# Uneven 320/256 row split for the phase-1 GEMM tiles and their evacuations

A Trainium2 kernel in Tile, reviewed for correctness before it was run.

## The reference

~~~python
import jax, jax.numpy as jnp
from jax import lax
import numpy as np
D_MODEL = 2048
BATCH = 1
SEQ = 512
DEPTH = 1
DEC_BATCH = 8
DEC_SEQ = 8
PAST_LEN = 2048
PAGE_SIZE = 128
N_HEADS = 8
HEAD_DIM = 128
ATT_WIDTH = N_HEADS * HEAD_DIM
CONV_WIDTH = D_MODEL - ATT_WIDTH
CONV_K = 31
D_FF = 4 * D_MODEL
PLE_DIM = 256
Q_BLOCK = 128
EPS = 1e-6
IN_WIDTH = 3 * ATT_WIDTH + N_HEADS + 2 * CONV_WIDTH
FORGET_BIAS_MIN = 3.0
FORGET_BIAS_MAX = 10.0
kernel_name = 'fox_conformer_hybrid_step'
def rms_norm(x, g):
    xf = x.astype(jnp.float32)
    y = xf * lax.rsqrt(jnp.mean(xf * xf, axis=-1, keepdims=True) + EPS)
    return (y * g.astype(jnp.float32)).astype(x.dtype)
def layer_norm(x, g, b):
    xf = x.astype(jnp.float32)
    mu = jnp.mean(xf, axis=-1, keepdims=True)
    xc = xf - mu
    y = xc * lax.rsqrt(jnp.mean(xc * xc, axis=-1, keepdims=True) + EPS)
    return (y * g.astype(jnp.float32) + b.astype(jnp.float32)).astype(x.dtype)
def mixer_inputs(x, g_mix, w_in, b_f):
    h = rms_norm(x, g_mix) @ w_in
    B, L = x.shape[0], x.shape[1]
    q, k, v, f_logit, c_in = jnp.split(
        h, [ATT_WIDTH, 2 * ATT_WIDTH, 3 * ATT_WIDTH, 3 * ATT_WIDTH + N_HEADS], axis=-1)
    q = q.reshape(B, L, N_HEADS, HEAD_DIM)
    k = k.reshape(B, L, N_HEADS, HEAD_DIM)
    v = v.reshape(B, L, N_HEADS, HEAD_DIM)
    logf = jax.nn.log_sigmoid((f_logit + b_f).astype(jnp.float32))
    u = c_in[..., :CONV_WIDTH] * jax.nn.sigmoid(c_in[..., CONV_WIDTH:])
    return q, k, v, logf, u
def fox_attention_prompt(q, k, v, logf):
    B, L = q.shape[0], q.shape[1]
    scale = HEAD_DIM ** -0.5
    c = jnp.cumsum(logf, axis=1).transpose(0, 2, 1)
    kpos = jnp.arange(L)
    def block(i):
        start = i * Q_BLOCK
        qs = lax.dynamic_slice_in_dim(q, start, Q_BLOCK, axis=1)
        cq = lax.dynamic_slice_in_dim(c, start, Q_BLOCK, axis=2)
        s = jnp.einsum('bqhd,bkhd->bhqk', qs, k).astype(jnp.float32) * scale
        s = s + cq[..., :, None] - c[..., None, :]
        qpos = start + jnp.arange(Q_BLOCK)
        s = jnp.where(kpos[None, :] <= qpos[:, None], s, -jnp.inf)
        p = jax.nn.softmax(s, axis=-1).astype(v.dtype)
        return jnp.einsum('bhqk,bkhd->bqhd', p, v)
    out = lax.map(block, jnp.arange(L // Q_BLOCK))
    return out.transpose(1, 0, 2, 3, 4).reshape(B, L, N_HEADS, HEAD_DIM)
def fox_attention_sample(q, k_new, v_new, logf_new, k_past, v_past, logf_past):
    T = q.shape[1]
    P = k_past.shape[1]
    scale = HEAD_DIM ** -0.5
    lp = logf_past.astype(jnp.float32)
    r_past = (lax.cumsum(lp, axis=1, reverse=True) - lp).transpose(0, 2, 1)
    cn = jnp.cumsum(logf_new, axis=1).transpose(0, 2, 1)
    s_past = jnp.einsum('bqhd,bkhd->bhqk', q, k_past).astype(jnp.float32) * scale
    s_past = s_past + cn[..., :, None] + r_past[..., None, :]
    s_new = jnp.einsum('bqhd,bkhd->bhqk', q, k_new).astype(jnp.float32) * scale
    s_new = s_new + cn[..., :, None] - cn[..., None, :]
    causal = jnp.arange(T)[None, :] <= jnp.arange(T)[:, None]
    s_new = jnp.where(causal, s_new, -jnp.inf)
    p = jax.nn.softmax(jnp.concatenate([s_past, s_new], axis=-1), axis=-1).astype(v_new.dtype)
    return (jnp.einsum('bhqk,bkhd->bqhd', p[..., :P], v_past)
            + jnp.einsum('bhqk,bkhd->bqhd', p[..., P:], v_new))
def conv_heads(u_ext, conv_w, conv_b, ln_g, ln_b):
    y = lax.conv_general_dilated(
        u_ext, conv_w[:, None, :], window_strides=(1,), padding='VALID',
        dimension_numbers=('NWC', 'WIO', 'NWC'), feature_group_count=CONV_WIDTH)
    y = layer_norm(y + conv_b, ln_g, ln_b)
    return jax.nn.silu(y)
def finish_layer(x, attn, conv_y, pe, g_attn_out, w_out, g_mlp, w_up, w_down, g_ple, w_ple, w_ple_gate):
    B, L = x.shape[0], x.shape[1]
    attn = rms_norm(attn, g_attn_out.reshape(N_HEADS, HEAD_DIM)).reshape(B, L, ATT_WIDTH)
    x = x + jnp.concatenate([attn, conv_y], axis=-1) @ w_out
    hid = jnp.square(jax.nn.relu(rms_norm(x, g_mlp) @ w_up))
    x = x + hid @ w_down
    gate = jax.nn.sigmoid(rms_norm(x, g_ple) @ w_ple_gate)
    return x + (pe @ w_ple) * gate
def setup_inputs(seed: int = 0) -> dict:
    key = jax.random.key(seed)
    ks = jax.random.split(key, 32)
    n_pages = PAST_LEN // PAGE_SIZE
    n_used = DEC_BATCH * n_pages
    n_phys = (5 * n_used + 3) // 4
    f32 = jnp.float32
    nrm = lambda k, shape, s: (jax.random.normal(k, shape, f32) * s).astype(f32)
    perm = jax.random.permutation(ks[0], n_phys)[:n_used]
    page_table = perm.reshape(DEC_BATCH, n_pages).astype(jnp.int32)
    bias_base = jnp.linspace(FORGET_BIAS_MIN, FORGET_BIAS_MAX, N_HEADS, dtype=f32)
    cache_logf = jax.nn.log_sigmoid(
        bias_base + 0.5 * jax.random.normal(ks[5], (DEPTH, n_phys, PAGE_SIZE, N_HEADS), f32))
    return {
        'x_prompt': nrm(ks[1], (BATCH, SEQ, D_MODEL), 1.0),
        'x_sample': nrm(ks[2], (DEC_BATCH, DEC_SEQ, D_MODEL), 1.0),
        'cache_k': nrm(ks[3], (DEPTH, n_phys, PAGE_SIZE, N_HEADS, HEAD_DIM), 1.0),
        'cache_v': nrm(ks[4], (DEPTH, n_phys, PAGE_SIZE, N_HEADS, HEAD_DIM), 1.0),
        'cache_logf': cache_logf.astype(f32),
        'state_conv': nrm(ks[6], (DEPTH, DEC_BATCH, CONV_K - 1, CONV_WIDTH), 0.5),
        'page_table': page_table,
        'p_prompt': nrm(ks[7], (DEPTH, BATCH, SEQ, PLE_DIM), 1.0),
        'p_sample': nrm(ks[8], (DEPTH, DEC_BATCH, DEC_SEQ, PLE_DIM), 1.0),
        'w_in': nrm(ks[9], (DEPTH, D_MODEL, IN_WIDTH), D_MODEL ** -0.5),
        'b_f': bias_base[None, :] + nrm(ks[10], (DEPTH, N_HEADS), 0.2),
        'conv_w': nrm(ks[11], (DEPTH, CONV_K, CONV_WIDTH), CONV_K ** -0.5),
        'conv_b': nrm(ks[12], (DEPTH, CONV_WIDTH), 0.01),
        'conv_ln_g': 1.0 + nrm(ks[13], (DEPTH, CONV_WIDTH), 0.1),
        'conv_ln_b': nrm(ks[14], (DEPTH, CONV_WIDTH), 0.01),
        'g_attn_out': 1.0 + nrm(ks[15], (DEPTH, ATT_WIDTH), 0.1),
        'w_out': nrm(ks[16], (DEPTH, D_MODEL, D_MODEL), D_MODEL ** -0.5),
        'g_mix': 1.0 + nrm(ks[17], (DEPTH, D_MODEL), 0.1),
        'g_mlp': 1.0 + nrm(ks[18], (DEPTH, D_MODEL), 0.1),
        'w_up': nrm(ks[19], (DEPTH, D_MODEL, D_FF), D_MODEL ** -0.5),
        'w_down': nrm(ks[20], (DEPTH, D_FF, D_MODEL), D_FF ** -0.5),
        'g_ple': 1.0 + nrm(ks[21], (DEPTH, D_MODEL), 0.1),
        'w_ple': nrm(ks[22], (DEPTH, PLE_DIM, D_MODEL), PLE_DIM ** -0.5),
        'w_ple_gate': nrm(ks[23], (DEPTH, D_MODEL, D_MODEL), D_MODEL ** -0.5),
        'g_final': 1.0 + nrm(ks[24], (D_MODEL,), 0.1),
    }
def reference(x_prompt, x_sample, cache_k, cache_v, cache_logf, state_conv, page_table,
              p_prompt, p_sample, w_in, b_f, conv_w, conv_b, conv_ln_g, conv_ln_b,
              g_attn_out, w_out, g_mix, g_mlp, w_up, w_down, g_ple, w_ple, w_ple_gate, g_final):
    dec_b, n_pages = page_table.shape
    page = cache_k.shape[2]
    past = n_pages * page
    xp, xs = x_prompt, x_sample
    kp, vp, lfp, cvp = [], [], [], []
    ksm, vsm, lfs, cvs = [], [], [], []
    for l in range(DEPTH):
        post = (g_attn_out[l], w_out[l], g_mlp[l], w_up[l], w_down[l], g_ple[l], w_ple[l], w_ple_gate[l])
        q, k, v, logf, u = mixer_inputs(xp, g_mix[l], w_in[l], b_f[l])
        attn = fox_attention_prompt(q, k, v, logf)
        u_ext = jnp.concatenate([jnp.zeros((u.shape[0], CONV_K - 1, CONV_WIDTH), u.dtype), u], axis=1)
        cy = conv_heads(u_ext, conv_w[l], conv_b[l], conv_ln_g[l], conv_ln_b[l])
        xp = finish_layer(xp, attn, cy, p_prompt[l], *post)
        kp.append(k); vp.append(v); lfp.append(logf); cvp.append(u_ext[:, -(CONV_K - 1):])
        q, k, v, logf, u = mixer_inputs(xs, g_mix[l], w_in[l], b_f[l])
        k_past = cache_k[l][page_table].reshape(dec_b, past, N_HEADS, HEAD_DIM)
        v_past = cache_v[l][page_table].reshape(dec_b, past, N_HEADS, HEAD_DIM)
        lf_past = cache_logf[l][page_table].reshape(dec_b, past, N_HEADS)
        attn = fox_attention_sample(q, k, v, logf, k_past, v_past, lf_past)
        u_ext = jnp.concatenate([state_conv[l].astype(u.dtype), u], axis=1)
        cy = conv_heads(u_ext, conv_w[l], conv_b[l], conv_ln_g[l], conv_ln_b[l])
        xs = finish_layer(xs, attn, cy, p_sample[l], *post)
        ksm.append(k); vsm.append(v); lfs.append(logf); cvs.append(u_ext[:, -(CONV_K - 1):])
    y_prompt = rms_norm(xp, g_final)
    y_sample = rms_norm(xs, g_final)
    return (y_prompt, y_sample,
            jnp.stack(kp), jnp.stack(vp), jnp.stack(lfp), jnp.stack(cvp),
            jnp.stack(ksm), jnp.stack(vsm), jnp.stack(lfs), jnp.stack(cvs))
_drawn_inputs = setup_inputs
def setup_inputs(seed=0):
    import zlib
    import numpy as np
    out = dict(_drawn_inputs(seed))
    spreads = {}
    factors = {'conv_b': 8.0, 'conv_ln_b': 8.0, 'g_ple': 4.895}
    for name, (base, spread) in spreads.items():
        noise = np.random.default_rng([zlib.crc32(name.encode()), seed]).standard_normal(out[name].shape)
        drawn = base * np.exp(spread * noise) if base else spread * noise
        out[name] = __import__('jax').numpy.asarray(drawn.astype(out[name].dtype))
    for name, factor in factors.items():
        out[name] = (out[name] * factor).astype(out[name].dtype)
    return out
~~~

## The kernel before

This version passed the check below.

Parts that the change does not touch are left out, as marked.

~~~python
from collections import deque
from contextlib import ExitStack
import numpy as np
import concourse.bass as bass
import concourse.tile as tile
from concourse import mybir
F32 = mybir.dt.float32
F32R = mybir.dt.float32r
I32 = mybir.dt.int32
AF = mybir.ActivationFunctionType
ALU = mybir.AluOpType
AX = mybir.AxisListType
PSUM = bass.MemoryType.PSUM
DRAM = bass.MemoryType.DRAM
NR = 576
NPR = 512
HR = 288
KT = 16
NH = 8
NB = 8
NPG = 16
EPS = 1e-6
SCALE = 128.0 ** -0.5
NEG = -1.0e30
DEC_RATE = 0.485
DOWN_FIRST = (3, 3, 3, 4, 5, 6, 7, 8)
DOWN_PART = 7
RING = 8
OUT_ORDER = (0, 1, 4, 5, 6, 7, 2, 3)
C_ID, C_SELH, C_UM, C_CM, C_BM = 0, 128, 256, 272, 280
C_KEEP = 288
C_TRIU, C_SLOW, C_MASK = 288, 416, 544
C_SELG = 672
# ... lines 34 to 36 left out
C_TRIS = C_M128 + 2
C_T2 = C_TRIS + 32
C_END = C_T2 + 64
# ... lines 40 to 79 left out
class WStream:
    AHEAD, RAW = 2, 4
# ... lines 82 to 84 left out
    def dma(self, n):
        while self.sent < min(n, len(self.srcs)):
            t = self.pool.tile([128, 4, 128], F32, name="wraw", tag="wraw", bufs=self.RAW)
# ... lines 88 to 90 left out
    def high(self, c):
        if c >= len(self.srcs) or c in self.hl:
            return
        self.dma(c + self.RAW)
        hi = self.pool.tile([128, 4, 128], F32R, name="whi", tag="whi", bufs=3)
        lo = self.pool.tile([128, 4, 128], F32R, name="wlo", tag="wlo", bufs=3)
        self.nc.scalar.activation(hi, self.raw[c], AF.Copy)
        self.hl[c] = hi, lo
    def low(self):
# ... lines 100 to 111 left out
class Kern:
    def __init__(self, tc, a):
        self.tc, self.nc, self.a = tc, tc.nc, a
    def split_hi(self, out, in_, **kw):
        self.nc.scalar.activation(out, in_, AF.Copy, **kw)
    def split_lo(self, out, in_, hi):
        self.nc.vector.tensor_tensor(out, in_, f(hi), ALU.subtract)
# ... lines 119 to 121 left out
    def rsqrt_steps(self, pool, out, ms, shape, tag, t=None):
        nc = self.nc
        if t is None:
            t = pool.tile(shape, F32, name=f"rq{tag}", tag=f"rq{tag}")
# ... lines 126 to 133 left out
    def row_rsqrt(self, ps, pool, dg, acc, out, n):
# ... lines 135 to 139 left out
        ms, rs, t = (pool.tile([128, 5], F32, name=x, tag=x) for x in ("rrm", "rrs", "rrt"))
# ... lines 141 to 145 left out
        for o, m in ((0, 512), (512, 64)):
            yield
            nc.tensor.matmul(pt[:, :m], self.ones, dg[:, o:o + m], start=True, stop=True)
            nc.scalar.activation(out[:, o:o + m], pt[:, :m], AF.Copy)
    def half_rsqrt(self, pt, dg, n, out):
        nc = self.nc
        ms, rs, t = (self.aux.tile([128, 3], F32, name=x, tag=x) for x in ("hrm", "hrs", "hrt"))
# ... lines 153 to 159 left out
        yield o
    def row_sums(self, pt, x, first, last):
        for i in range(3):
            self.nc.tensor.matmul(pt[:96, 2 * i:2 * i + 2], x[:, 96 * i:96 * i + 96], self.ones[:, :2], start=first, stop=last and (first or i == 2))
    heads = keys = 0
    draining = False
    later = []
    def build(self):
        tc, nc, a = self.tc, self.nc, self.a
        with ExitStack() as top:
            dram = top.enter_context(tc.tile_pool(name="dram", bufs=1, space=DRAM))
            self.am = [dram.tile([128, 2, NR], F32, name=f"am{j}") for j in range(8)]
            self.ypre = [dram.tile([128, NR], F32, name=f"ypre{j}") for j in range(8)]
            self.pl = [dram.tile([128, 2, NR], F32, name=f"pl{j}") for j in range(8)]
            self.x1 = [dram.tile([128, 2, NR], F32, name=f"x1_{j}") for j in range(8)]
            self.x2 = [dram.tile([128, 2, NR], F32, name=f"x2_{j}") for j in range(8)]
            self.up_in = [dram.tile([128, 7, HR], F32, name=f"ui{j}") for j in range(8)]
            self.qd = [dram.tile([128, NPR], F32, name=f"qd{j}") for j in range(8)]
            self.oc = [dram.tile([128, 8, 128], F32, name=f"oc{j}") for j in range(2)]
            self.down_in = [dram.tile([128, 7, HR], F32, name=f"di{j}") for j in range(32)]
            cst = top.enter_context(tc.tile_pool(name="cst", bufs=1))
            self.ones = cst.tile([128, 128], F32, name="ones")
            nc.gpsimd.memset(self.ones, 1.0)
            self.es2 = top.enter_context(ExitStack())
            self.vecs = cst.tile([128, 4, KT], F32, name="vecs")
            nc.sync.dma_start(self.vecs, a["vecs"])
            self.ident = cst.tile([128, 128], F32, name="ident")
            self.g_mix, self.g_mlp, self.g_ple, self.g_fin = (self.vecs[:, i, :] for i in range(4))
            ENG = mybir.EngineType
# ... lines 189 to 191 left out
    def phase1(self):
        tc, nc, a = self.tc, self.nc, self.a
        es, pes, mes = ExitStack(), ExitStack(), ExitStack()
        P = lambda name, bufs, **k: es.enter_context(tc.tile_pool(name=name, bufs=bufs, **k))
        Q = lambda name, bufs: pes.enter_context(tc.tile_pool(name=name, bufs=bufs, space=PSUM))
        c1, sm = P("c1", 1), P("sm", 2)
        wes, xs, st, des = ExitStack(), ExitStack(), ExitStack(), ExitStack()
        xp = xs.enter_context(tc.tile_pool(name="xp", bufs=1, side="right"))
        w1 = wes.enter_context(tc.tile_pool(name="w1", bufs=3, side="right"))
        stp = self.stp = st.enter_context(tc.tile_pool(name="stp", bufs=1, reuse_waits="tile"))
        xqp = st.enter_context(tc.tile_pool(name="xq", bufs=1, reuse_waits="tile"))
        ps_, pt_, po_, pu = Q("ps", 2), Q("pt", 1), Q("po", 1), Q("pu", 2)
        self.c1, self.w1, self.sm = c1, w1, sm
        S_ = lambda: ps_.tile([128, 512], F32, name="S", tag="S")
        T_ = lambda: pt_.tile([128, 512], F32, name="T", tag="T")
        O_ = lambda: po_.tile([128, 512], F32, name="O", tag="O")
        U_ = lambda: pu.tile([128, 2, 512], F32, name="U", tag="U")
        self.S_, self.T_, self.O_, self.U_ = S_, T_, O_, U_
        wt = lambda t: [a["w_main"][t][:, j:j + 4, :] for j in range(0, KT, 4)]
        order = [("q", 4), ("q", 5), ("q", 6), ("q", 7), ("k", 0), ("v", 0), ("k", 1), ("v", 1)]
        order = [x for c, q in enumerate(order) for x in (("c", c), q)]
        order += [(n, h) for h in range(2, 8) for n in "kv"]
        place = {"q": 0, "k": 8, "v": 16}
# ... lines 215 to 221 left out
        self.xh, self.xl = zip(*((xp.tile([128, 2, NR], F32R, name=f"xh{j}"), xp.tile([128, 2, NR], F32R, name=f"xl{j}"))
                                 for j in range(8)))
        rb = self.rb = c1.tile([128, NR], F32, name="rb")
        raw = [xqp.tile([128, 2, NR], F32, name=f"xraw{j}") for j in range(8)]
# ... lines 226 to 232 left out
        warm = c1.tile([128, 1], F32, name="warm")
        nc.scalar.activation(warm, self.ones[:, :1], AF.Copy)
        self.ws.high(0)
        idle = O_()
        for _ in range(18):
            nc.tensor.matmul(idle[:, :128], self.ones, self.ones, start=True, stop=True)
        idx = stp.tile([128, 1], I32, name="idx")
        nc.sync.dma_start(idx, a["page_table"].rearrange("b p -> (b p)")[:, None])
        nc.sync.dma_start(self.ident, a["cpack"][:, :128])
        ck = c1.tile([128, C_KEEP - 128], F32, name="ck")
# ... lines 243 to 245 left out
        wf = stp.tile([128, KT, 8], F32, name="wf")
        nc.sync.dma_start(wf, a["w_f"])
        cs = stp.tile([128, C_END - C_KEEP], F32, name="cs")
        nc.sync.dma_start(cs, a["cpack"][:, C_KEEP:])
        self.cp = Shift(cs, C_KEEP)
        pti = self.pti = c1.tile([1, 128], I32, name="pti")
        nc.sync.dma_start(pti, a["page_table"].rearrange("b p -> (b p)")[None, :])
        bfb = c1.tile([128, 8], F32, name="bfb")
        nc.sync.dma_start(bfb, a["b_f"].broadcast_to([128, 8]))
        cv = self.cv = c1.tile([128, 8, 34], F32, name="cv")
        nc.sync.dma_start(cv, a["convp"])
        gat = self.gat = c1.tile([128, 8], F32, name="gat")
# ... lines 258 to 260 left out
        us = [U_(), U_()]
        first = self.gemm_pair(us)
        def square(j):
            nc.scalar.activation(raw[j], raw[j], AF.Square)
            if j:
                nc.vector.tensor_tensor(raw[0], raw[0], raw[j], ALU.add)
        for j in range(8):
            for i in range(2):
                g = self.g_mix[:, 2 * j + i:2 * j + i + 1]
                self.split_hi(self.xh[j][:, i, :], raw[j][:, i, :], scale=g)
                nc.vector.scalar_tensor_tensor(self.xl[j][:, i, :], raw[j][:, i, :], g, f(self.xh[j][:, i, :]),
                                               ALU.mult, ALU.subtract)
                if j == 0 and i == 0:
                    self.ws.low()
            next(first)
            if j >= 4:
                square(j - 4)
        self.q_s = c1.tile([128, 8, 88], F32, name="q_s")
        nc.gpsimd.memset(self.q_s[:, :, 64:], 0.0)
        self.k_s = c1.tile([128, 8, 64], F32, name="k_s")
        self.v_s = c1.tile([64, 8, 128], F32, name="v_s")
        self.att_s = c1.tile([128, 8, 64], F32, name="att_s")
        self.ysum = c1.tile([128, NR], F32, name="ysum")
        self.mlu = c1.tile([128, 2, 16], F32, name="mlu")
        self.PTs = []
        for i in range(2):
            t = c1.tile([128, 152], F32, name=f"PTs{i}")
            nc.gpsimd.memset(t[:, 128:], 0.0)
            self.PTs.append(t)
        self.PTm = c1.tile([64, 4, 56], F32, name="PTm")
        nc.gpsimd.memset(self.PTm, 0.0)
        self.cb = c1.tile([128, 512], F32R, name="cb")
        nc.gpsimd.memset(f(self.cb), 0.0)
        side, att, fq = deque(), deque(), deque()
        D = {"credit": 0.0, "half": 0, "dec": None, "mid": None}
# ... lines 296 to 303 left out
        def half():
# ... lines 305 to 316 left out
            if D["credit"] >= 1.0:
                D["credit"] -= 1.0
                if next(D["dec"], self) is self and D["mid"] is None:
                    des.close()
                    D["mid"] = mes.enter_context(tc.tile_pool(name="mid", bufs=2, reuse_waits="tile"))
# ... lines 322 to 326 left out
        def norm():
# ... lines 328 to 335 left out
            yield
            rr = self.row_rsqrt(S_, sm, raw[3][:, 0, :], acc, rb, 2048.0)
            next(rr)
            next(fp)
            yield
            for _ in rr:
                yield
            for h in range(3):
                self.evac_q(h, l0[h], l0[h])
            yield from fp
        def late(u, t):
            nc.scalar.activation(t.rearrange("p (a b) -> p a b", a=2), u[:, :, :HR], AF.Copy)
            return t
        cb, heads = {}, {}
        l0 = [late(us[h], raw[1][:, h, :]) for h in range(2)]
        att.append(norm())
        fq.append(past)
        run(self.gemm_tile(lambda u: l0.append(late(u, raw[2][:, 0, :]))))
# ... lines 354 to 360 left out
        self.dec = des.enter_context(tc.tile_pool(name="dec", bufs=1, reuse_waits="tile"))
        dec = D["dec"] = self.decode()
        next(dec)
        for kind, i in order:
# ... lines 365 to 372 left out
            if kind == "k":
                hb = heads[i] = {"q": self.hd.tile([128, NR], F32, name="q", tag="q", bufs=2)}
                nc.gpsimd.dma_start(hb["q"][:, :NPR], self.qd[i])
            if kind == "q":
                t = hd.tile([128, NR], F32, name="q", tag="q", bufs=2)
# ... lines 378 to 404 left out
        next(rows)
        first = self.gemm_tile(self.out_evac)
        for _ in range(6):
            next(first)
        for _ in rows:
            pass
        mes.close()
        es.close()
        self.outproj(first)
        pes.close()
        wes.close()
        xs.close()
    def mm6(self, u, wh, wl, xh, xl, first, last):
        for n, (w, x) in enumerate(((wh, xh), (wh, xl), (wl, xh))):
            for r in range(2):
                self.nc.tensor.matmul(u[:, r, :HR], w, x[:, r * HR:(r + 1) * HR],
                                      start=first and n == 0, stop=last and n == 2)
    def chunk(self, u, c, k0, k1):
        hi, lo = c
        for k in range(k0, k1):
            kt, i = k // 2, k % 2
            self.mm6(u, hi[:, k % 4, :], lo[:, k % 4, :], self.xh[kt][:, i, :], self.xl[kt][:, i, :], k == 0, k == KT - 1)
    def gemm_tile(self, evac):
# ... lines 428 to 445 left out
    def f_proj(self, wf, bfb):
        nc, a, c1, sm, cp = self.nc, self.a, self.c1, self.stp, self.cp
        wfr = sm.tile([128, KT, 16], F32R, name="wfr")
# ... lines 449 to 452 left out
        for kt in range(KT):
            for n, x in enumerate((self.xh, self.xl)):
                for r in range(2):
                    nc.tensor.matmul(u[:16, r, :HR], wfr[:, kt, :], x[kt // 2][:, kt % 2, r * HR:(r + 1) * HR],
                                     start=(kt == 0 and n == 0), stop=(kt == KT - 1 and n == 1))
        yield
        fT = sm.tile([16, NR], F32, name="fT")
        nc.vector.tensor_tensor(fT.rearrange("p (a b) -> p a b", a=2), u[:16, :, :HR],
                                self.rb[:16, :].rearrange("p (a b) -> p a b", a=2), ALU.mult)
        yield
        t = self.T_()
# ... lines 464 to 466 left out
        fn = sm.tile([128, 5, 16], F32, name="fn")
# ... lines 468 to 470 left out
        z = sm.tile([128, 5, 8], F32, name="z")
# ... lines 472 to 474 left out
        e = sm.tile([128, 5, 8], F32, name="e_")
        s = sm.tile([128, 5, 8], F32, name="s_")
        s2 = sm.tile([128, 5, 8], F32, name="s2_")
        pz = sm.tile([128, 5, 8], F32, name="pz_")
# ... lines 479 to 492 left out
        lf = c1.tile([128, 5, 8], F32, name="lf")
# ... lines 494 to 496 left out
        ld = sm.tile([128, 4, 2, 8], F32, name="ld")
        for i in range(2):
            nc.vector.tensor_copy(ld[:, :, i, :], lf[:, :4, :])
        LB = sm.tile([64, 8, 8], F32, name="LB")
# ... lines 501 to 503 left out
        LD = sm.tile([64, 2, 8, 2, 4], F32, name="LD")
# ... lines 505 to 515 left out
        cn = c1.tile([128, 4, 8], F32, name="cn")
# ... lines 517 to 529 left out
        self.cns = c1.tile([128, 16], F32, name="cns")
# ... lines 531 to 533 left out
        self.Rn = c1.tile([128, 64], F32R, name="Rn")
        self.hilo_rows(sm, self.Rn, t[:, :64], 128, 64, -1.0, cp[:, C_M128:C_M128 + 1], cp[:, C_M128 + 1:C_M128 + 2])
        own = sm.tile([128, 8], F32, name="own")
# ... lines 537 to 539 left out
    def hilo_rows(self, pool, out, src, p, n, sign, mh, ml):
        nc = self.nc
        v = pool.tile([128, 512], F32, name="hr_v", tag="hr_v")
        h = pool.tile([128, 512], F32R, name="hr_h", tag="hr_h")
        nc.scalar.activation(v[:p, :n], src, AF.Copy, scale=sign)
        nc.vector.tensor_copy(h[:p, :n], v[:p, :n])
        nc.vector.tensor_tensor(v[:p, :n], v[:p, :n], f(h[:p, :n]), ALU.subtract)
        nc.vector.tensor_scalar(v[:p, :n], v[:p, :n], ml, None, ALU.mult)
        nc.vector.scalar_tensor_tensor(out, f(h[:p, :n]), mh, v[:p, :n], ALU.mult, ALU.add)
    def past_bias(self, idx):
        tc, nc, a, c1, cp = self.tc, self.nc, self.a, self.c1, self.cp
        self.R = c1.tile([128, 2048], F32R, name="R")
        pb = self.stp
        lfg = pb.tile([128, 1024], F32, name="lfg")
# ... lines 554 to 556 left out
        L = pb.tile([128, NPG, 128], F32, name="L")
# ... lines 558 to 568 left out
        suf = pb.tile([128, NPG, 128], F32, name="suf")
# ... lines 570 to 584 left out
    def small_operands(self):
        nc, c1, cp = self.nc, self.c1, self.cp
        self.identR = c1.tile([128, 128], F32R, name="identR")
        nc.gpsimd.tensor_copy(self.identR, self.ident)
        self.maskR = c1.tile([128, 128], F32R, name="maskR")
        nc.gpsimd.tensor_copy(self.maskR, cp[:, C_MASK:C_MASK + 128])
        self.sel16R = c1.tile([128, 8], F32R, name="sel16R")
        nc.gpsimd.tensor_copy(self.sel16R, cp[:, C_SEL16:C_SEL16 + 8])
        self.selG = c1.tile([128, 2, 128], F32R, name="selG")
        nc.gpsimd.tensor_copy(self.selG.rearrange("p a b -> p (a b)"), cp[:, C_SELG:C_SELG + 256])
    def evac_kv(self, u, nm, h, hb):
        nc, a = self.nc, self.a
        t = self.hd.tile([128, NR], F32, name=nm, tag=nm, bufs=2 if nm != "v" else 1)
        tv, rv = t.rearrange("p (a b) -> p a b", a=2), self.rb.rearrange("p (a b) -> p a b", a=2)
        nc.vector.tensor_tensor(tv, u[:, :, :HR], rv, ALU.mult)
        if nm == "k":
            nc.gpsimd.tensor_copy(self.k_s[:, h, :], t[:, NPR:])
            self.keys += 1
        nc.gpsimd.dma_start(a["o_k" if nm == "k" else "o_v"][:, h, :], t)
        hb[nm] = t
    def evac_q(self, h, t, u):
        nc = self.nc
        two = lambda t: t if len(t.shape) == 3 else t.rearrange("p (a b) -> p a b", a=2)
        nc.vector.scalar_tensor_tensor(two(t), two(u)[:, :, :HR], SCALE, two(self.rb), ALU.mult, ALU.mult)
        nc.gpsimd.tensor_copy(self.q_s[:, h, :64], t[:, NPR:])
        nc.gpsimd.dma_start(self.qd[h], t[:, :NPR])
    def flush_later(self):
        for fn in self.later:
            fn()
        self.later = []
    def prompt_head(self, h, hb):
        nc, hd, sm = self.nc, self.hd, self.sm
        q, k = hb["q"], hb["k"]
        o = hd.tile([128, 4, 128], F32, name="o", tag="o")
        l4 = sm.tile([128, 4], F32, name="l4", tag="l4")
        ss = sm.tile([128, 4], F32, name="ss", tag="ss")
        ps, pTs = {}, {}
        def scores(qt):
# ... lines 623 to 628 left out
            p = ps[qt] = hd.tile([128, 512], F32, name="p", tag="p", bufs=2)
            mx = sm.tile([128, 1], F32, name="mx", tag="mx")
# ... lines 631 to 634 left out
        def turned(qt):
# ... lines 636 to 639 left out
            pT = pTs[qt] = hd.tile([128, 512], F32, name="pT", tag="pT", bufs=1)
            nc.scalar.activation(pT[:, :n], t[:, :n], AF.Copy)
            nc.vector.reciprocal(l4[:, qt:qt + 1], l4[:, qt:qt + 1])
        def values(qt, vn):
# ... lines 644 to 647 left out
            rl = l4[:, qt:qt + 1]
            nc.scalar.activation(o[:, qt, :], op[:, :128], AF.Copy, scale=rl)
            nc.scalar.activation(op[:, :128], op[:, :128], AF.Square, scale=rl, accum_out=ss[:, qt:qt + 1])
        scores(0)
# ... lines 652 to 661 left out
        vn = hd.tile([128, 4, 128], F32, name="vn", tag="va", bufs=2)
        nc.scalar.activation(vn.rearrange("p a b -> p (a b)"), t, AF.Copy)
        t = self.S_()
        nc.tensor.transpose(t[:64, :128], v[:, NPR:], self.ident)
        nc.scalar.activation(self.v_s[:, h, :], t[:64, :128], AF.Copy)
        self.heads += 1
        yield
        for qt in range(4):
# ... lines 670 to 674 left out
            if qt == 3:
                nc.vector.tensor_scalar(ss, ss, 1.0 / 128.0, EPS, ALU.mult, ALU.add)
                rs = sm.tile([128, 4], F32, name="rs", tag="rs")
# ... lines 678 to 685 left out
        am = hd.tile([128, 512], F32, name="amt", tag="va", bufs=2)
        nc.scalar.activation(am, t, AF.Copy, scale=self.gat[:, h:h + 1])
        nc.gpsimd.dma_start(self.am[h // 2][:, h % 2, :NPR], am)
    def decode(self):
        tc, nc, a, dec, sm = self.tc, self.nc, self.a, self.dec, self.sm
        tiles = ([], [])
        def load(i, m):
            while len(tiles[i]) < min(m, 128):
                n = len(tiles[i])
                g, b = n // 64, n // 8 % 8
                t = dec.tile([128, 2, 4, 128], F32, name="kv"[i], tag="kv"[i] * 2, bufs=(5, 4)[i])
# ... lines 697 to 703 left out
        for n in range(66):
# ... lines 705 to 708 left out
            if 1 <= n < 65:
# ... lines 710 to 713 left out
                nc.scalar.activation(self.PTs[m % 2][:, :128].rearrange("p (a q) -> p a q", q=8),
                                     t.rearrange("p (a q) -> p a q", q=32)[:, :, :8], AF.Copy)
                del ps[m]
            if n < 64:
                u, c = n // 4, n % 4
                g, b = u // 8, u % 8
                if c == 0:
                    mx = sm.tile([128, 4], F32, name="dmx", tag="dmx")
                    l4 = sm.tile([128, 4], F32, name="dl4", tag="dl4")
# ... lines 723 to 732 left out
                p = ps[n] = dec.tile([128, 512], F32, name="dp", tag="dp", bufs=2)
                nc.vector.tensor_scalar(p, s, self.cns[:, u:u + 1], None, ALU.add, ALU.max, accum_out=mx[:, c:c + 1])
                nm = sm.tile([128, 1], F32, name="dnm", tag="dnm")
                nc.vector.tensor_scalar(nm, mx[:, c:c + 1], -1.0, None, ALU.mult)
                self.later.append(lambda p=p, nm=nm, l=l4[:, c:c + 1]:
                                  nc.scalar.activation(p, p, AF.Exp, bias=nm, accum_out=l))
                if c == 2 and u < 15:
                    selU = {u: selU[u], u + 1: self.unit_selector(u + 1)}
                load(0, 2 * n + 6)
# ... lines 742 to 757 left out
    def unit_selector(self, u):
        t = self.sm.tile([128, 128], F32R, name="selU", tag="selU")
        self.nc.scalar.activation(t, self.selH, AF.Copy, scale=self.um[:, u:u + 1])
        return t
    def unit_end(self, u, mx, l4, o):
# ... lines 763 to 765 left out
        nm = sm.tile([128, 1], F32, name="unm", tag="unm")
        nc.vector.tensor_scalar(nm, mu, -1.0, None, ALU.mult)
        al = sm.tile([128, 4], F32, name="ual", tag="ual")
# ... lines 769 to 771 left out
        oc = sm.tile([128, 128], F32, name="uoc", tag="uoc")
# ... lines 773 to 776 left out
    def finish(self, g, S, T, mid=None):
        nc, sm = self.nc, self.sm
        V = nc.vector.tensor_tensor
        s8 = lambda name: sm.tile([128, 8], F32, name=name, tag=name, bufs=1)
        row = lambda t: t[:, :, None].broadcast_to([128, 8, 8])
        nb = 8 if mid else 4
        if mid:
            part = lambda name: mid.tile([128, 8, 128], F32, name=name, tag="fc")
            PTm = mid.tile([64, 8, 56], F32, name="PTm8", tag="PTm8", bufs=1)
            nc.gpsimd.memset(PTm, 0.0)
            S8 = T8 = lambda: self.U_().rearrange("p a b -> p (a b)")
        else:
            part = lambda name: self.cnp.tile([128, 4, 128], F32, name=name, tag="cn", bufs=3)
# ... lines 790 to 801 left out
        pn = sm.tile([128, 8, 8], F32, name="pn", tag="pn", bufs=1)
# ... lines 803 to 827 left out
        pT = sm.tile([64, 128], F32, name="fpT", tag="fpT", bufs=1)
        nc.scalar.activation(pT, t[:64, :128], AF.Copy)
        for i in range(8 // nb):
            bs = slice(nb * i, nb * i + nb)
# ... lines 832 to 842 left out
            for b in range(nb):
                for h in range(4):
                    nc.tensor.matmul(u[32 * h:32 * h + 32, b * 128:b * 128 + 128],
                                     PTm[:, b, h * 8:h * 8 + 32], self.v_s[:, 4 * g + h, :], start=True, stop=True)
            on = part("fon")
            V(on, u.rearrange("p (b d) -> p b d", d=128), wide(w2), ALU.mult)
            V(on, on, oc, ALU.add)
            sq = oc
            nc.scalar.activation(sq, on, AF.Square)
            yield
            ss = t8[:, bs]
# ... lines 854 to 859 left out
            yield from self.rsqrt_steps(sm, rs, ss, [128, nb], f"f{nb}")
            V(on, on, rs[:, :, None].broadcast_to([128, nb, 128]), ALU.mult)
            yield
            t = T8()
            for j in range(nb):
                nc.tensor.transpose(t[:, j * 128:j * 128 + 128], on[:, j, :], self.ident)
            for h in range(4):
                nc.scalar.activation(self.att_s[:, 4 * g + h, 8 * nb * i:8 * nb * i + 8 * nb].rearrange("p (b q) -> p b q", q=8),
                                     t.rearrange("p (b h q) -> p b h q", b=nb, h=4)[:, :, h, :8], AF.Copy,
                                     scale=self.gat[:, 4 * g + h:4 * g + h + 1])
        for j in range(2 * g, 2 * g + 2):
            nc.sync.dma_start(self.am[j][:, :, NPR:], self.att_s[:, 2 * j:2 * j + 2, :])
    def evac_cin(self, u, i, ct, hb):
        nc, a, hd = self.nc, self.a, self.hd
        rv = self.rb.rearrange("p (a b) -> p a b", a=2)
        if i == 0:
            t = hd.tile([128, NR], F32, name="cval", tag="q", bufs=2)
            nc.vector.tensor_tensor(t.rearrange("p (a b) -> p a b", a=2), u[:, :, :HR], rv, ALU.mult)
            hb["val"] = t
            return
        z = hd.tile([128, NR], F32, name="cgate", tag="k", bufs=2)
        nc.vector.tensor_tensor(z.rearrange("p (a b) -> p a b", a=2), u[:, :, :HR], rv, ALU.mult)
        self.glu(z, ct, hb)
    def glu(self, z, ct, hb):
        nc, a, hd = self.nc, self.a, self.hd
        nc.scalar.activation(z, z, AF.Sigmoid)
        ue = self.cnp.tile([128, 542], F32, name="ue", tag="vacc")
        us = hd.tile([128, 8, 38], F32, name="us", tag="us")
        state = lambda: hd.tile([128, 8, 30], F32, name="st", tag="st")
# ... lines 889 to 900 left out
    def conv_tile(self, ct, ue, us):
        nc, hd = self.nc, self.hd
        y = self.w1.tile([128, NR], F32, name="y", tag="y", bufs=1)[:, :NPR]
        ys = self.sm.tile([128, 8, 8], F32, name="ys", tag="ys")
        for j in range(31):
            w = self.cv[:, ct, j:j + 1]
            b = self.cv[:, ct, 31:32]
            t = self.sm.tile([128, 8, 8], F32, name="cvt", tag="cvt", bufs=1)
# ... lines 909 to 928 left out
    def conv_norm(self):
        nc, cnp = self.nc, self.cnp
        one = lambda name: cnp.tile([128, NR], F32, name=name, tag="cn", bufs=3)
# ... lines 932 to 937 left out
        acc = cnp.tile([128, NR], F32, name="vacc", tag="vacc")
# ... lines 939 to 959 left out
        yield from self.row_rsqrt(self.S_, self.sm, self.w1.tile([128, NR], F32, name="ldg", tag="y", bufs=1), acc, acc, 1024.0)
        yield
        for ct in range(8):
# ... lines 963 to 969 left out
            e = self.w1.tile([128, NR], F32, name="lsg", tag="y", bufs=1)
# ... lines 971 to 975 left out
    def ple_loads(self, mid):
        nc, a = self.nc, self.a
        self.pp = mid.tile([128, 2, NR], F32, name="praw", tag="p", bufs=1)
# ... lines 979 to 982 left out
    def ple_weights(self, mid, e):
        if e < 4:
            self.wple[e] = mid.tile([128, 8, 128], F32, name="wple", tag="wple")
            self.nc.gpsimd.dma_start(self.wple[e], self.a["w_ple"][e])
    def ple(self, mid):
        nc = self.nc
        for e in range(8):
            pr = mid.tile([128, 2, NR], F32, name="plt", tag="plt")
            w = self.wple[e // 2]
            for n in range(2):
# ... lines 993 to 1003 left out
                else:
                    nc.scalar.activation(out, u[:, :, :HR], AF.Copy)
                yield
    def out_rows(self, mid):
        nc = self.nc
        rp = {}
        def load(j):
            rp[j] = mid.tile([128, 2, NR], F32, name="rp", tag="rp")
# ... lines 1012 to 1025 left out
        load(7)
        yield
        build(6)
        build(7)
    def out_evac(self, u):
        nc = self.nc
        two = lambda t: t.rearrange("p (a b) -> p a b", a=2)
        nc.vector.tensor_tensor(two(self.oc_[:, self.on % 2, :]), u[:, :, :HR], two(self.rx), ALU.add)
    def outproj(self, gen):
        nc, a = self.nc, self.a
        self.open2()
        bg, t2 = self.bg, self.t2
        for n in range(KT):
            self.on = n
            if n % 2 == 0:
                bg.flush_all(0)
                self.oc_ = t2.tile([128, 2, NR], F32, name="c", tag="c", bufs=3)
            self.rx = self.w2.tile([128, NR], F32, name="rx", tag="t5", bufs=1)
            nc.sync.dma_start(self.rx, a["x"][:, n, :])
            h = 6 if n == 0 else 0
            for _ in gen:
                bg.spend(EL(512) / 2)
                if n == KT - 4 and h == 0:
                    for i in range(4):
                        self.W.dma(i)
                if n == KT - 3 and h % 2:
                    bg.spend(self.W.ahead(h // 2))
                if n == KT - 1 and h in (2, 4, 6):
                    bg.spend(self.W.prep(h // 2 - 1))
                bg.run(8 * n + h, 1.6)
                h += 1
            if n % 2 and n < KT - 1:
                self.fin_of[0, n // 2] = bg.add(0, self.fin_out(n // 2, self.oc_))
            gen = self.gemm_tile(self.out_evac)
    PRODS = ((0, 2, 0), (5, 6, 4), (6, 5, 5), (4, 4, 3), (1, 3, 1), (2, 0, 2), (3, 1, 6))
    def open2(self):
        tc, nc, es = self.tc, self.nc, self.es2
        P = lambda name, bufs, **k: es.enter_context(tc.tile_pool(name=name, bufs=bufs, reuse_waits="tile", **k))
# ... lines 1064 to 1069 left out
        self.acc2 = self.aux.tile([128, NR], F32, name="acc2")
        self.rb2 = self.aux.tile([128, NR], F32, name="rb2")
        self.rb3 = self.aux.tile([128, HR], F32, name="rb3")
        self.none = self.aux.tile([128, 6], F32, name="none")
# ... lines 1074 to 1081 left out
    def place(self, shape, dtype, name):
        n = 2 if self.made % RING < 2 else RING - 2
        return self.ring().tile(shape, dtype, name=name, tag="xs", bufs=n)
    def plan(self):
# ... lines 1086 to 1088 left out
        for r in range(8):
            for p in range(8):
                if r < len(ends[p]):
                    segs.append((2, p, ends[p][r - 1] if r else 0, ends[p][r]))
        segs += [(3, 0, 0, 8)] + [(g, p, 0, 8) for g in (4, 5) for p in range(1, 8)]
# ... lines 1094 to 1105 left out
    def buf(self, name):
        return self.t2.tile([128, 2, NR], F32, name=name, tag="b", bufs=2)
    def pairbuf(self, src):
        r = self.buf("rp")
        self.nc.sync.dma_start(r, src)
        return r
    def squares(self, p, x):
# ... lines 1113 to 1128 left out
    def operands(self, c, g):
        if g is not None:
            cg = self.buf("cg")
            for i in range(2):
                self.nc.scalar.activation(cg[:, i, :], c[:, i, :], AF.Copy, scale=g[:, i:i + 1])
            c = cg
            yield -1
        T = self.buf("T").rearrange("p a (b n) -> p (a b) n", b=2)
# ... lines 1137 to 1143 left out
    def fin_out(self, p, c):
# ... lines 1145 to 1149 left out
        if p in (0, 1, 7):
            s = self.xslot() if p < 2 else self.last
            yield from self.split7(s, cg, T)
            h = self.slots[1, p] = Slot()
# ... lines 1154 to 1161 left out
    def phase2(self):
        tc, nc, a = self.tc, self.nc, self.a
        es = self.es2
        P = lambda name, bufs, **k: es.enter_context(tc.tile_pool(name=name, bufs=bufs, reuse_waits="tile", **k))
        self.xsB = P("xsB", RING - 2, side="right")
        pp = P("pp", 8, space=PSUM)
        self.P_ = lambda: pp.tile([128, 512], F32, name="P", tag="P")
        t2, bg, buf, pairbuf = self.t2, self.bg, self.buf, self.pairbuf
        rb = self.rb2
        BC = [128, 2, NR]
        rbb = rb[:, None, :].broadcast_to(BC)
        V = nc.vector.tensor_tensor
        def fin_up(p, c, r, final):
# ... lines 1175 to 1195 left out
        def unit(i):
            while len(units) <= i:
                t = self.place([128, 3, 2, NR], F32R, "xs")
                units.extend(t[:, j] for j in range(3))
# ... lines 1200 to 1208 left out
        def fin_gate(p, c, r, g):
            halves = rows_of(g)
            n = HR * len(halves)
            c, r = c[:, :, :n], [x[:, :, :n] for x in r]
            yield -1
# ... lines 1214 to 1222 left out
            for h in halves:
                o = (h - halves[0]) * HR
                for i in range(2):
                    nc.scalar.activation(x3(p, h, c)[:, i, :], c[:, i, o:o + HR], AF.Copy, scale=self.g_fin[:, 2 * p + i:2 * p + i + 1])
            yield -1
            acc = self.acc2[:, halves[0] * HR:halves[0] * HR + n]
# ... lines 1229 to 1237 left out
        def first_half():
# ... lines 1239 to 1244 left out
            yield -2
            nc.scalar.activation(self.rb3, next(rs)[:, :HR], AF.Copy)
            yield -1
            for p in (7, 0, 1, 2, 3, 4, 5, 6):
# ... lines 1249 to 1252 left out
        def gate_rows(p, g):
            if g == 3:
                return pairbuf(self.pl[p]), pairbuf(self.x2[p])
            r, o = buf("rp"), (g - 4) * HR
            for i, src in enumerate((self.pl[p], self.x2[p])):
                nc.gpsimd.dma_start(r[:, :, i * HR:i * HR + HR], src[:, :, o:o + HR])
            return r[:, :, :HR], r[:, :, HR:]
        pre = (None, lambda p, final: None,
# ... lines 1261 to 1264 left out
        def mk(g, j):
# ... lines 1266 to 1268 left out
            else:
                t = self.xslot()
                h.hi, h.lo = t[:, 0], t[:, 1]
            src = (self.up_in, self.down_in, self.x2)[g - 1][j]
            def load():
                bg.flush(fin_of[g - 1, j])
                nc.gpsimd.dma_start(f(h.lo), src)
            if g < 3:
                load()
            def build():
                if g == 3:
                    load()
                yield -3 if g == 2 and j >= RING else -2
                if g < 3:
                    yield from self.slot(t)
# ... lines 1284 to 1290 left out
            h.work = bg.add(1, build())
        quadlist = [(si, k) for si, ks in enumerate(self.orders) for k in ks]
        lastuse, seg0 = {}, {}
        for t, (si, k) in enumerate(quadlist):
            lastuse[min(segs[si][0], 3), k] = t
            seg0.setdefault(si, t)
        lastseg = {sg[:2]: si for si, sg in enumerate(segs)}
        segend = {si: t for t, (si, k) in enumerate(quadlist)}
        hooks = {}
        hook = lambda t, fn: hooks.setdefault(t, []).append(fn)
        seq = [(g, j) for g, n in ((1, 8), (2, 32), (3, 8)) for j in range(n)]
        at = 0
        for n in range(RING, len(seq)):
            g, j = seq[n]
            at = max(at, lastuse[(2, 32 - RING + (2 * j + 1) // 3) if g == 3 else seq[n - RING]])
# ... lines 1306 to 1308 left out
        for j in range(2, 7):
            mk(1, j)
        self.last = self.xslot()
        fin_of[0, 7] = bg.add(0, self.fin_out(7, self.oc_))
        slots[1, 7] = Slot()
        slots[1, 7].work = fin_of[0, 7]
        prev, recent = None, deque([None] * 3, 3)
        for t, (si, k) in enumerate(quadlist):
            g, p, *_ = segs[si]
            ks = self.orders[si]
            n, i = len(ks), t - seg0[si]
            if prev:
                pg, ppr, c, r, pfinal, pp_ = prev
                if pg >= 3:
                    cost = self.plain_end(ppr, c, rb)
                else:
                    cost = self.combine_tail(ppr, EL)
# ... lines 1326 to 1349 left out
            for fn in hooks.get(t, ()):
                fn()
            if g == 2 and p in (1, 2):
                bg.nudge(2)
            slow = p == 0 and g != 2
            if i == (n - 2 if g < 4 else 5) and not slow:
                if g > 1:
                    bg.flush_all(0)
# ... lines 1358 to 1361 left out
            else:
                bg.run(1000 + t, dt)
            if g == 1 and p == 0 and i + 2 < n and slots[1, ks[i + 2]].work:
                bg.flush(slots[1, ks[i + 2]].work)
            if i == n - 1:
# ... lines 1367 to 1372 left out
                if g >= 3:
                    c = t2.tile([128, 2, NR], F32, name="c", tag="c", bufs=3)
# ... lines 1375 to 1385 left out
        for i in range(2):
            V(c[:, i, :], ppr[i, 1][:, :HR], rb[:, HR:], ALU.mult)
            nc.scalar.activation(c[:, i, :], c[:, i, :], AF.Sigmoid)
        sq = buf("sq2")
# ... lines 1390 to 1393 left out
        for i in range(2):
            self.row_sums(pt, sq[:, i, :HR], False, i == 1)
            nc.scalar.activation(x3(p, 1, c)[:, i, :], c[:, i, :], AF.Copy, scale=self.g_fin[:, 2 * p + i:2 * p + i + 1])
        rs = self.half_rsqrt(pt, buf("dg")[:, 0, :], 2048.0, self.P_)
        next(rs)
        o = next(rs)[:, None, :HR].broadcast_to([128, 2, HR])
        for p in range(8):
            y = x3(p, 1)
            V(y, y, o, ALU.mult)
            (nc.sync, nc.scalar)[p % 2].dma_start(a["o_y"][1, :, 2 * p:2 * p + 2, :], y)
    def plain(self, pr, hi, lo, s, first, last, halves):
        nc = self.nc
        for nh, blocks in enumerate(((2, 3), (0, 1))):
            for kh, ia in enumerate(blocks):
                for r in halves:
                    if first and kh == 0:
                        pr[nh, r] = self.P_()
                    o, rows = pr[nh, r][:, :HR], slice(r * HR, r * HR + HR)
                    nc.tensor.matmul(o, hi[:, ia, :], s.hi[:, kh, rows], start=first and kh == 0, stop=False)
                    nc.tensor.matmul(o, hi[:, ia, :], s.lo[:, kh, rows], start=False, stop=False)
                    nc.tensor.matmul(o, lo[:, ia, :], s.hi[:, kh, rows], start=False, stop=last and kh == 1)
    def plain_end(self, pr, c, rb):
        first = min(r for _, r in pr)
        for (nh, r), o in pr.items():
# ... lines 1418 to 1420 left out
    def tsums(self, T, c):
        V = self.nc.vector.tensor_tensor
# ... lines 1423 to 1444 left out
    def combine_head(self, pr):
        nc, t2 = self.nc, self.t2
        q = lambda i: pr[i][:, :HR]
        c = t2.tile([128, 2, NR], F32, name="c", tag="c", bufs=3)
        c11, c12, c22 = c[:, 0, :HR], c[:, 0, HR:], c[:, 1, HR:]
        wt = self.w2.tile([128, 2, HR], F32, name="t5", tag="t5", bufs=1)
# ... lines 1451 to 1456 left out
    def combine_tail(self, pr, EL):
        nc = self.nc
        V = nc.vector.tensor_tensor
# ... lines 1460 to 1510 left out
class QStream:
# ... lines 1512 to 1515 left out
    def dma(self, l):
        if l < len(self.loads) and l not in self.raw:
            src, m, _ = self.loads[l]
            t = self.k.w2r.tile([128, 2, 7, 128], F32, name="w2r", tag="w2r", bufs=4)
            self.nc.sync.dma_start(t[:, :m, :4], src)
            self.raw[l] = t
    def sums(self, l):
# ... lines 1523 to 1530 left out
        V = self.nc.vector.tensor_tensor
# ... lines 1532 to 1544 left out
    def prep(self, q):
# ... lines 1546 to 1555 left out
        hi = self.pool.tile([128, 7, 128], F32R, name="w2h", tag="w2h", bufs=3)[:, :n]
        lo = self.pool.tile([128, 7, 128], F32R, name="w2l", tag="w2l", bufs=3)[:, :n]
# ... lines 1558 to 1574 left out
def layout(inp):
    g = {k: np.asarray(v) for k, v in inp.items()}
    C = np.ascontiguousarray
# ... lines 1578 to 1609 left out
OUTS = {
# ... lines 1611 to 1613 left out
def unlayout(r):
# ... lines 1615 to 1620 left out
    C = np.ascontiguousarray
# ... lines 1622 to 1626 left out
def kernel(**inputs):
# ... lines 1628 to 1632 left out
    for n, v in arrays.items():
        args[n[3:]] = nc.dram_tensor(n, v.shape, mybir.dt.from_np(v.dtype), kind="ExternalInput").ap()
    for n, s in OUTS.items():
        args[n] = nc.dram_tensor(n, s, F32, kind="ExternalOutput").ap()
# ... lines 1637 to 1641 left out
~~~

## The change

The phase-1 projections and the output projection multiply each weight block by 576 activation rows, in two matmuls that land in the two PSUM banks of a `U` tile. The change replaces the even 288/288 cut by a table `ROWS` of 320 and 256 rows, which `mm6` uses. The evacuations for q, k, v, the conv inputs, the early parked tiles and the output projection follow the same table, one instruction per bank, with a shared helper `scaled`. The arithmetic and the SBUF row order stay as they were.

~~~diff
--- before.py
+++ after.py
@@ -14,8 +14,9 @@
 DRAM = bass.MemoryType.DRAM
 NR = 576
 NPR = 512
 HR = 288
+ROWS = ((0, 320), (320, 576))
 KT = 16
 NH = 8
 NB = 8
 NPG = 16
@@ -343,9 +344,10 @@
             for h in range(3):
                 self.evac_q(h, l0[h], l0[h])
             yield from fp
         def late(u, t):
-            nc.scalar.activation(t.rearrange("p (a b) -> p a b", a=2), u[:, :, :HR], AF.Copy)
+            for r, (i, j) in enumerate(ROWS):
+                nc.scalar.activation(t[:, i:j], u[:, r, :j - i], AF.Copy)
             return t
         cb, heads = {}, {}
         l0 = [late(us[h], raw[1][:, h, :]) for h in range(2)]
         att.append(norm())
@@ -415,11 +417,10 @@
         wes.close()
         xs.close()
     def mm6(self, u, wh, wl, xh, xl, first, last):
         for n, (w, x) in enumerate(((wh, xh), (wh, xl), (wl, xh))):
-            for r in range(2):
-                self.nc.tensor.matmul(u[:, r, :HR], w, x[:, r * HR:(r + 1) * HR],
-                                      start=first and n == 0, stop=last and n == 2)
+            for r, (i, j) in enumerate(ROWS):
+                self.nc.tensor.matmul(u[:, r, :j - i], w, x[:, i:j], start=first and n == 0, stop=last and n == 2)
     def chunk(self, u, c, k0, k1):
         hi, lo = c
         for k in range(k0, k1):
             kt, i = k // 2, k % 2
@@ -594,21 +595,24 @@
         nc.gpsimd.tensor_copy(self.selG.rearrange("p a b -> p (a b)"), cp[:, C_SELG:C_SELG + 256])
     def evac_kv(self, u, nm, h, hb):
         nc, a = self.nc, self.a
         t = self.hd.tile([128, NR], F32, name=nm, tag=nm, bufs=2 if nm != "v" else 1)
-        tv, rv = t.rearrange("p (a b) -> p a b", a=2), self.rb.rearrange("p (a b) -> p a b", a=2)
-        nc.vector.tensor_tensor(tv, u[:, :, :HR], rv, ALU.mult)
+        self.scaled(t, u)
         if nm == "k":
             nc.gpsimd.tensor_copy(self.k_s[:, h, :], t[:, NPR:])
             self.keys += 1
         nc.gpsimd.dma_start(a["o_k" if nm == "k" else "o_v"][:, h, :], t)
         hb[nm] = t
     def evac_q(self, h, t, u):
         nc = self.nc
-        two = lambda t: t if len(t.shape) == 3 else t.rearrange("p (a b) -> p a b", a=2)
-        nc.vector.scalar_tensor_tensor(two(t), two(u)[:, :, :HR], SCALE, two(self.rb), ALU.mult, ALU.mult)
+        for r, (i, j) in enumerate(ROWS):
+            src = u[:, r, :j - i] if len(u.shape) == 3 else u[:, i:j]
+            nc.vector.scalar_tensor_tensor(t[:, i:j], src, SCALE, self.rb[:, i:j], ALU.mult, ALU.mult)
         nc.gpsimd.tensor_copy(self.q_s[:, h, :64], t[:, NPR:])
         nc.gpsimd.dma_start(self.qd[h], t[:, :NPR])
+    def scaled(self, t, u):
+        for r, (i, j) in enumerate(ROWS):
+            self.nc.vector.tensor_tensor(t[:, i:j], u[:, r, :j - i], self.rb[:, i:j], ALU.mult)
     def flush_later(self):
         for fn in self.later:
             fn()
         self.later = []
@@ -870,16 +874,15 @@
         for j in range(2 * g, 2 * g + 2):
             nc.sync.dma_start(self.am[j][:, :, NPR:], self.att_s[:, 2 * j:2 * j + 2, :])
     def evac_cin(self, u, i, ct, hb):
         nc, a, hd = self.nc, self.a, self.hd
-        rv = self.rb.rearrange("p (a b) -> p a b", a=2)
         if i == 0:
             t = hd.tile([128, NR], F32, name="cval", tag="q", bufs=2)
-            nc.vector.tensor_tensor(t.rearrange("p (a b) -> p a b", a=2), u[:, :, :HR], rv, ALU.mult)
+            self.scaled(t, u)
             hb["val"] = t
             return
         z = hd.tile([128, NR], F32, name="cgate", tag="k", bufs=2)
-        nc.vector.tensor_tensor(z.rearrange("p (a b) -> p a b", a=2), u[:, :, :HR], rv, ALU.mult)
+        self.scaled(z, u)
         self.glu(z, ct, hb)
     def glu(self, z, ct, hb):
         nc, a, hd = self.nc, self.a, self.hd
         nc.scalar.activation(z, z, AF.Sigmoid)
@@ -1028,10 +1031,10 @@
         build(6)
         build(7)
     def out_evac(self, u):
         nc = self.nc
-        two = lambda t: t.rearrange("p (a b) -> p a b", a=2)
-        nc.vector.tensor_tensor(two(self.oc_[:, self.on % 2, :]), u[:, :, :HR], two(self.rx), ALU.add)
+        for r, (i, j) in enumerate(ROWS):
+            nc.vector.tensor_tensor(self.oc_[:, self.on % 2, i:j], u[:, r, :j - i], self.rx[:, i:j], ALU.add)
     def outproj(self, gen):
         nc, a = self.nc, self.a
         self.open2()
         bg, t2 = self.bg, self.t2
~~~

## The check

The check is the build for the chip, then a run in the instruction-level simulator with its race detector on. The run must end, and the outputs must be finite and agree with the reference within bounds. The ways it can end:

A. it passes
B. a data race: two accesses to the same memory (SBUF, PSUM or DRAM) that nothing orders, a PSUM bank conflict among them
C. a semaphore race: a wait that different increments can meet, or an increment or clear that is not ordered with a wait and can change what the wait sees
D. deadlock or hang: instructions wait on each other for ever, whether the build finds the cycle, the simulator stops, or the run times out
E. NaN or inf turns up in an output or on the way
F. wrong values: finite, but they differ from the reference by more than the check allows
G. a read of memory that was never written or still holds another tile's data, or an access out of bounds
H. the build refuses the kernel: no space, an operand or instruction that the hardware rules do not allow, or a check of the builder such as low-precision accumulation
I. the chip stops the program with an error

## The review, before the run

The risk is a mismatch between producer and consumer. `mm6` now leaves rows 0–319 in `u[:, 0, :320]` and rows 320–575 in `u[:, 1, :256]`. A reader still using `u[:, :, :HR]` would take rows 0–287 from bank 0, lose 288–319, and read 32 columns (256–287) of bank 1 that this group never wrote.

**Readers of tiles filled by `mm6`**
- `late` serves the two tiles of `gemm_pair(us)` and the third early q tile. It copies `u[:, r, :j - i]` to `t[:, i:j]`, so the parked copy is in natural row order.
- `evac_q` has two kinds of source. A PSUM `u` has three dims and uses the banked slice. A parked `l0[h]` is a 2-D AP, `raw[1][:, h, :]` or `raw[2][:, 0, :]`, and uses `u[:, i:j]`, which matches what `late` wrote. The destination was already 2-D, since `t[:, NPR:]` is taken from it.
- `evac_kv` and both branches of `evac_cin` go through `scaled`, with `self.rb[:, i:j]` on the same rows.
- `out_evac` adds `self.rx[:, i:j]` into `oc_[:, self.on % 2, i:j]`.

**Readers left at 288**
- `f_proj` issues its own matmuls into `u[:16, r, :HR]` with `r * HR` slices and reads `u[:16, :, :HR]`. It is self-consistent.
- `ple` still evacuates `u[:, :, :HR]`, and its matmuls are in omitted lines. This place deserves the least trust: if it called `mm6`, 32 columns would be stale. `mm6` needs high and low parts of weights and activations. The tiles shown for this path are only F32 (`praw`, `wple`, `plt`), with no F32R pair. A plain fp32 product with its own `HR` split is by far the likelier reading.
- `plain`, `combine_head` and `plain_end` use one-bank `P` tiles and their own `HR` matmuls. They never touch `ROWS`.

**Shapes and banks.** 320 + 256 = 576 = `NR`, with no gap or overlap. `U` is `[128, 2, 512]` F32, so each `r` is one 2 KiB bank. 320 columns are 1280 bytes and 256 are 1024, both inside the limit of one bank per matmul that the Trainium skill gives in "PSUM — Partial Sum Buffer".

**Accumulation.** `start=first and n == 0` still fires once per bank, at k = 0, and all later matmuls of that bank write the same columns. Each chain still has 16 × 3 = 48 matmuls per bank, in the same order, so sums per element are unchanged.

**Ordering and slots.** Each evacuation is now two instructions on the same engine, reading one bank each and writing disjoint columns. Tile orders PE before them and releases the `U` slot after both. The following reads, such as `nc.gpsimd.dma_start(self.qd[h], t[:, :NPR])` and `q_s` from `t[:, NPR:]`, depend on the second write, and the DMA on both. Row 512 lies in the second segment, so `t[:, :NPR]` spans both writes, which range tracking covers.

**In-place q.** `self.evac_q(h, l0[h], l0[h])` reads and writes identical ranges elementwise, as before.

**Single-buffer tiles.** `rx` (tag `t5`, one buffer) is loaded once per n and read by both adds before the next n allocates. No tile allocation or first-write order changes, so no new slot cycle appears.

**Scheduling.** The credit and background bookkeeping visible here around the changed GEMM tiles is advanced at generator steps, not at instructions. `mm6` still issues six matmuls and no yield moved.

**Names.** The loop variables `i, j` are local to `mm6`, `late`, `evac_q`, `scaled` and `out_evac`. `evac_cin` keeps its parameter `i` because the loop is inside `scaled`. `chunk` passes its `i` before `mm6` rebinds its own.

**Numerics and operands.** Dtypes are unchanged, and each VectorE instruction has at most one PSUM tensor input.

The remaining doubt is omitted code: `gemm_pair`, the main loop and `ple`. Nothing visible suggests another consumer of an `mm6` tile.

A 92%, B 1%, C 0.5%, D 1%, E 0.5%, F 2%, G 2%, H 1%, I 0%.

Forecast: A.

## The result

The version passed the check. It also gave the right result on a Trainium2 chip.

## Which parts matter

Each of these was run through the same check:

- the change without its part at lines 347 to 347 (from `nc.scalar.activation(t.rearrange("p (a b) -> p a b", a=2), u[:, :, :HR`) of the kernel before: read memory that it had not written, or went out of bounds ("RuntimeError: Attempt to read data for psum tensor U_275 (id: 2) accessed memory that's partially uninitialized")
- the change without its part at lines 419 to 599 (from `for r in range(2):`) of the kernel before: read memory that it had not written, or went out of bounds ("RuntimeError: Attempt to read data for psum tensor U_275 (id: 2) accessed memory that's partially uninitialized")

## Why

**What has to agree.** `mm6` decides where each of the 576 activation rows lands in a `U` tile, and every reader of that tile must follow the same split. After the change `mm6` writes `u[:, r, :j - i]` from `x[:, i:j]`. Bank 0 then holds rows 0–319 in columns 0–319, and bank 1 holds rows 320–575 in columns 0–255. A reader of both banks must place their columns by that split, which the new readers do by walking `ROWS` with the same `r`, `i` and `j`.

**The parked tiles (`late`), shown by a run.** With only line 347 put back, `late` copies `u[:, :, :HR]`, that is columns 0–287 of both banks. Bank 1 then has only 256 written columns, so 256–287, 32 columns, were never written. The simulator stopped with "accessed memory that's partially uninitialized" on `U_275`. Every other reader of an `mm6` tile was already in the new form, so the failing read is the one in `late`.

**The producer (`mm6`), shown by a run.** The second run put lines 419 to 599 back, which covers `mm6` and the evacuation line of `evac_kv`. The matmuls then fill 288 columns of each bank, while `late` reads `u[:, 0, :320]`. Columns 288–319 of bank 0 were not written. The report names the same tensor, `U_275`, which fits the same reader failing from the other side. The restored `evac_kv` line agrees with the restored `mm6`, so it does not explain this failure.

**The remaining readers, by reading.** These were not taken out one at a time (not run):
- `evac_kv` and both branches of `evac_cin` go through `scaled`, which uses `self.rb[:, i:j]` on the same rows.
- `evac_q` takes `u[:, r, :j - i]` for a PSUM tile and `u[:, i:j]` for a parked 2-D tile. `late` writes the parked tile in natural row order, so the second form is right. The two forms cannot be swapped: on the 3-D tile `u[:, i:j]` would slice the bank dim, and the 2-D tile has no third dim for `u[:, r, :j - i]`.
- `out_evac` adds `self.rx[:, i:j]` into `oc_[:, self.on % 2, i:j]`.

**Code that keeps 288.** `f_proj` writes `u[:16, r, :HR]` and reads `u[:16, :, :HR]` within itself, so it does not depend on `ROWS`. `ple` still evacuates `u[:, :, :HR]`. Its matmuls are left out above, and the pass shows that its producer fills those columns.

**Banks and accumulation.** 320 and 256 fp32 columns are 1280 and 1024 bytes, each inside one 2 KiB bank. `start=first and n == 0` fires once per bank at `k == 0`. Every later matmul of the chain writes the same columns, so each bank still accumulates 16 × 3 = 48 products in the old order.

**Ordering.** Each evacuation became two instructions on one engine, one per entry of `ROWS`, with disjoint outputs. A later read such as `nc.gpsimd.dma_start(self.qd[h], t[:, :NPR])` spans both outputs, because rows 0–511 cross row 320; the copies from `t[:, NPR:]` read only the second. Tile derives the waits from those accesses, and the race detector raised nothing.

**Not settled.** The two runs show that `mm6` and `late` must change together. They do not show how a slip in `evac_q`, `evac_cin` or `out_evac` would first be reported. They also say nothing about speed.

## On a chip

The simulator refused a read of unwritten PSUM columns, but a chip has no such check shown. The Trainium skill, "PSUM — Partial Sum Buffer", says that bytes a matmul does not write keep their old data and stay readable, so the same mismatch would be expected to give wrong numbers without an error (not run on the chip). This version itself gave the right result on a Trainium2 chip.

## The review in hindsight

The review was right. The deciding step was to state what an unconverted reader would see, "read 32 columns (256–287) of bank 1 that this group never wrote", and then to list the readers of an `mm6` tile in the printed code. The run without the `late` part failed in the way that sentence describes.

It also separated the two source shapes in `evac_q` and tied the 2-D one to what `late` writes, and it closed `f_proj` by showing that its writes and reads share `HR`. For `ple` it argued from tile dtypes that `mm6` is not the producer, and it kept that among the open places; the pass agrees.

The review gave F and G 2% each and did not say which of them a missed reader falls under. The two runs put it under G, since the simulator reports such a read before any values are compared.

## What to carry to other kernels

When a change moves the boundary at which a matmul result is split over PSUM banks, list every reader of that tile and check that each uses the same boundary, parked copies included. A producer and a reader on different boundaries can leave a strip of columns that is read but that this group did not write; in both runs here it was 32 columns. Code that does its own matmuls and its own reads can keep the old split, but confirm that both sides of it are its own.
